# A change to a kernel

A Trainium2 kernel in raw Bass. Each change is traced through the code before it is run; then its result is given, and at the end why.

## The inputs

From the reference program:

~~~python
D_MODEL = 1024
BATCH = 1
SEQ = 256
DEPTH = 1
GRID_W = 64
CTX_LEN = 256
HG_HEADS = 4
HG_DK = 128
HG_DV = 128
GLA_HEADS = 4
GLA_DK = 64
GLA_DV = 128
GLA_GATE_RANK = 16
GLA_GATE_NORM = 16.0
HG_KW = HG_HEADS * HG_DK
HG_VW = HG_HEADS * HG_DV
GLA_KW = GLA_HEADS * GLA_DK
GLA_VW = GLA_HEADS * GLA_DV
D_MIX = HG_VW + GLA_VW
CHUNK = 64
PEER_HEADS = 8
PEER_NKEYS = 128
PEER_EXPERTS = PEER_NKEYS * PEER_NKEYS
PEER_DQ = 256
PEER_TOPK = 16
PEER_BLOCK = 128
ALPHA = (2.0 * DEPTH) ** 0.25
BETA = (8.0 * DEPTH) ** -0.25
EPS = 1e-6
LB_FLOOR = 1e-30
IN_SPLITS = (HG_KW, HG_KW, HG_KW, HG_VW, HG_VW, GLA_KW, GLA_KW, GLA_VW, GLA_VW, GLA_GATE_RANK, GLA_GATE_RANK)
D_IN = sum(IN_SPLITS)
IN_SPLIT_POINTS = [int(p) for p in np.cumsum(IN_SPLITS)[:-1]]
DEPTH_2 = 2
N_META = 16
BLOCK = 128
SSD_HEADS = 8
SSD_HEAD_DIM = 64
SSD_D = SSD_HEADS * SSD_HEAD_DIM
SSD_GROUPS = 2
SSD_STATE = 64
SSD_CONV = 4
SSD_CONV_DIM = SSD_D + 2 * SSD_GROUPS * SSD_STATE
FOX_HEADS = 4
MLA_V = 64
def setup_inputs(seed=0):
    out = dict(first_inputs(seed))
    for name, value in second_inputs(seed + 1).items():
        if name != "x":
            out[name + "_2"] = value
    return out
def setup_inputs(seed=0):
    import zlib
    import numpy as np
    out = dict(_drawn_inputs(seed))
    spreads = {}
    factors = {'ctx': 3.313,
     'c_ctx': 4.581,
     'b_ada': 4.116,
     'w_gk2': 3.457,
     'b_gk': 8.0,
     'hg_norm': 8.0,
     'gla_norm': 8.0,
     'ln_gamma': 2.989,
     'ln_beta': 2.837,
     'conv_b_2': 6.134,
     'd_skip_2': 8.0,
     'ssd_norm_g_2': 7.728,
     'fox_f_b_2': 28.2,
     'mla_q_norm_g_2': 8.0,
     'mla_kv_norm_g_2': 8.0}
    for name, (base, spread) in spreads.items():
        noise = np.random.default_rng([zlib.crc32(name.encode()), seed]).standard_normal(out[name].shape)
        drawn = base * np.exp(spread * noise) if base else spread * noise
        out[name] = __import__('jax').numpy.asarray(drawn.astype(out[name].dtype))
    for name, factor in factors.items():
        out[name] = (out[name] * factor).astype(out[name].dtype)
    return out
~~~

## The kernel

This version passes the check below. Parts that the changes do not touch are left out, as marked.

~~~python
from contextlib import ExitStack
import numpy as np
import concourse.bass as bass
from concourse import mybir
from concourse.alu_op_type import AluOpType as ALU
F32 = mybir.dt.float32
F32R = mybir.dt.float32r
U32 = mybir.dt.uint32
I32 = mybir.dt.int32
ACT = mybir.ActivationFunctionType
AX = mybir.AxisListType
P = 128
D = 1024
KT = D // P
PN = 128
T1 = 256
TC = 512
SLOTS = 4
# ... lines 19 to 32 left out
N_ADA1, N_PROJ1, N_ADA2, N_OUT1, N_WQ = 16, 32, 32, 8, 16
# ... lines 34 to 42 left out
T2 = 272
# ... lines 44 to 47 left out
TILES = [(0, 16), (16, 128), (144, 128)]
# ... lines 49 to 97 left out
    def join(self):
        self.eng.wait_ge(self.sem, self.n)
def constants():
# ... lines 101 to 104 left out
    f["row"] = np.tile(np.arange(P, dtype=np.float32), (P, 1))
    f["row16"] = np.tile(np.arange(16, dtype=np.float32), (P, 1))
    masks = []
    for lev in range(7):
# ... lines 109 to 112 left out
    masks.append(np.eye(P, dtype=np.int32))
# ... lines 114 to 120 left out
def build(nc, io):
    with ExitStack() as ctx:
# ... lines 123 to 125 left out
        def s(name):
            if name not in sems:
                sems[name] = ctx.enter_context(nc.semaphore(name))
            return sems[name]
# ... lines 130 to 147 left out
        ps = ctx.enter_context(nc.psum_tensor("ps", [P, 8, 512], F32))
        def view(off, *dims):
            n = int(np.prod(dims))
            assert off + n <= ARENA
            v = arena[:, off:off + n]
            if len(dims) == 1:
                return v
            names = "abcd"[:len(dims)]
            return v.rearrange("p (" + " ".join(names) + ") -> p " + " ".join(names),
                               **{names[k]: dims[k] for k in range(1, len(dims))})
# ... lines 158 to 163 left out
        ident, ones, row, row16 = cst("ident"), cst("ones"), cst("row"), cst("row16")
        mask = masks[:, :].bitcast(I32).rearrange("p (l t) -> p l t", l=8)
        X = view(0, KT, TC)
# ... lines 167 to 185 left out
        OSQ = view(0, HEADS * T1)
        ORS = view(2048, HEADS * T1)
# ... lines 188 to 193 stand in the diff
        silc, sc1, sc2 = small[:, 40:56], small[:, 56:72], small[:, 76:84]
        lb_, lb1, lbA, lbC, lbt = (small[:, 8 * j:8 * j + 8] for j in range(5))
# ... lines 196 to 198 left out
        silc2 = silc.rearrange("p (k w) -> p k w", w=2)
# ... lines 200 to 203 left out
        ld = [s(f"block_loaded{i}") for i in range(SLOTS)]
        us = [s(f"block_used{i}") for i in range(SLOTS)]
        bank_read = [s(f"bank_read{i}") for i in range(8)]
        def slot(n, cols=None):
            return ring[:, n % SLOTS, :] if cols is None else ring2[:, n % SLOTS, 0:cols]
        def used(eng, n):
            eng.wait_ge(us[n % SLOTS], n // SLOTS + 1)
# ... lines 211 to 216 stand in the diff
        def parts(r, off, *dims):
# ... lines 218 to 225 left out
        TT = view(44032, 3, T1)
# ... lines 227 to 262 left out
        XV = view(14002, 6, T2)
        FQ = view(15634, 2, T2)
        FK = view(16178, 2, T2)
        CQ = view(16722, 3, T2)
        QM = view(17538, 4, T2)
        KM = view(18626, 4, T2)
# ... lines 269 to 272 left out
        AC = view(23058, T2)
        LN_ = view(23330, T2)
        TR = view(23602, 3, P)
        MX = view(23986, 8, T2)
        BI2 = view(26162, 4, T2)
# ... lines 278 to 283 stand in the diff
        YG = view(40034, 4, T2)
        maskq = c2[:, 0:3 * T2].rearrange("p (j t) -> p j t", j=3)
# ... lines 286 to 290 left out
        mxs = sm2[:, 8:16]
        sms = sm2[:, 16:24]
# ... lines 293 to 296 left out
        TURNED = [1, 3, 6, 7, 9, 12]
# ... lines 298 to 356 left out
        def mm(pe, out, lhsT, rhs, start, stop):
            return pe.matmul(out, lhsT, rhs, start=start, stop=stop)
        def fill(pe, b):
            if fills[b]:
                pe.wait_ge(bank_read[b], fills[b])
            fills[b] += 1
# ... lines 363 to 374 left out
        def channel_tile(pe, n, bank, rhs, N):
            fill(pe, bank)
            pe.wait_ge(ld[n % SLOTS], 16 * (n // SLOTS + 1))
            for k in range(KT):
                last = mm(pe, ps[:, bank, 0:N], slot(n)[:, k * P:(k + 1) * P], rhs[:, k, 0:N], k == 0, k == KT - 1)
            last.then_inc(us[n % SLOTS], 1)
        def token_tiles(pe, n, bank0, rhs, tiles, signal):
            for t in range(tiles):
                fill(pe, bank0 + t)
                src = rhs(t)
                for k in range(KT):
                    if t == 0 and k % 2 == 0:
                        pe.wait_ge(ld[(n + k // 2) % SLOTS], 16 * ((n + k // 2) // SLOTS + 1))
                    w = slot(n + k // 2)[:, 512 * (k % 2):512 * (k % 2) + 512]
                    last = mm(pe, ps[:, bank0 + t, :], src(k), w, k == 0, k == KT - 1)
                    if t == tiles - 1 and k % 2 == 1:
# ... lines 391 to 413 stand in the diff
            for j in range(8):
# ... lines 415 to 436 left out
            def gla_tokens(t):
# ... lines 438 to 444 stand in the diff
                    if g % 2 == 0:
                        fill(pe, j // 2)
# ... lines 447 to 516 left out
        def tensor_peer(pe):
# ... lines 518 to 523 left out
            for tt in range(2):
                for b in range(4):
                    bank = 4 - 4 * tt + b
                    fill(pe, bank)
                    pe.wait_ge(s("queries_out"), 4 * b + 4)
                    for w in range(4):
                        hh = 4 * b + w
# ... lines 531 to 533 left out
            for tt in range(2):
                fill(pe, 4 + tt)
                pe.wait_ge(s("choices_ready"), tt + 1)
                for w in range(3):
                    last = pe.transpose(ps[:, 4 + tt, w * P:(w + 1) * P], CH[:, tt, w, :], ident)
                last.then_inc(s("choices_turned"), 1)
            for b in range(2):
# ... lines 541 to 546 stand in the diff
                    for w in range(4):
                        last = mm(pe, ps[:, u, w * P:(w + 1) * P], OH[u][:, 0, w, :],
                                  OH[u][:, 1, w, :], True, True)
                    last.then_inc(s("weights_built"), 1)
# ... lines 551 to 587 left out
            def pair(m, first=False):
# ... lines 589 to 610 left out
        def tensor_layers(pe):
# ... lines 612 to 614 left out
            for L in range(NL):
                def fill2(b):
                    fill(pe, b)
# ... lines 618 to 727 left out
                for tt, (a, n) in enumerate(TILES):
                    fill2(tt)
                    last = mm(pe, ps[0:n, tt, 0:256], CQ[:, 2, a:a + n], slot(pos, SLOT_COLS)[:, 0:256], True, True)
                    last.then_inc(us[pos % SLOTS] if tt == 2 else s("mla_v"), 1)
# ... lines 732 to 740 left out
                for tt, (a, n) in enumerate(TILES):
                    fill2(3 + tt)
                    for j in range(4):
                        last = pe.transpose(ps[0:n, 3 + tt, j * P:(j + 1) * P], XV[:, j, a:a + n], ident)
                    last.then_inc(s("x_turned"), 1)
                for h in range(4):
# ... lines 747 to 771 stand in the diff
                            r = slice(64 * (h % 2), 64 * (h % 2) + 64)
                            for kt, (a, n) in enumerate(TILES):
# ... lines 774 to 798 stand in the diff
                    pe.wait_ge(s("ssd_squares"), L * 2 + (g + 1))
                    for k in range(2):
                        last = mm(pe, ps[:, g, 0:T2], ones, hSQ[:, 2 * g + k, :], k == 0, k == 1)
                    last.then_inc(s("ssd_sums"), 1)
                pe.wait_ge(s("mixed"), L + 1)
                for j in range(8):
# ... lines 805 to 809 left out
                    last.then_inc(us[pos % SLOTS], 1)
# ... lines 811 to 813 left out
        def turn_probs(pe, L, fill2, a_, qt):
            a, n = TILES[qt]
            pe.wait_ge(s("probs_ready"), L * 6 + (3 * a_ + qt + 1))
            for kt in range(qt + 1):
                ka, kn = TILES[kt]
                b = 4 + kt
                fill2(b)
                for h in range(4):
                    last = pe.transpose(ps[0:kn, b, h * P:h * P + n], PB[(3 * a_ + qt) % 2][0:n, h, ka:ka + kn], ident[0:n, 0:n])
                last.then_inc(s("probs_turned"), 1)
# ... lines 824 to 838 left out
        def vector_mixer(ve, dv):
            def bc(ap, n):
                return ap.unsqueeze(len(ap.shape)).to_broadcast([*ap.shape, n])
# ... lines 842 to 844 left out
            ve.nop().then_inc(s("eps_ready"), 1)
# ... lines 846 to 848 left out
            ve.tensor_tensor(lbt, lbp, lbp, ALU.subtract).then_inc(s("lb_steps"), 1)
# ... lines 850 to 857 left out
            dv.join()
# ... lines 859 to 865 stand in the diff
            ve.tensor_scalar(sc1, mod[:, 8:16, :].rearrange("p k w -> p (k w)"), 1.0, None,
                             ALU.add).then_inc(s("scale_ready"), 1)
# ... lines 868 to 877 left out
            ve.nop().then_inc(bank_read[4], 1)
            ve.nop().then_inc(bank_read[5], 1)
# ... lines 880 to 961 left out
            def exponents(lev):
                m = 1 << lev
                buf = AB[lev % 2]
                if lev >= 2:
                    ve.wait_ge(s("scores_ready"), lev - 1)
                Pf1, Pb0 = split(Pf[:, :, 1:T1 + 1], m), split(Pb[:, :, 0:T1], m)
                def mid(p):
                    v = p[:, :, 0:T1].rearrange("p g (b m) -> p g b m", m=2 * m)[:, :, :, m:m + 1]
                    return v.to_broadcast([P, GROUPS, T1 // (2 * m), m])
                (k1, k2), (q1, q2) = split(buf[:, 0], m), split(buf[:, 1], m)
                ve.tensor_tensor(k1, mid(Pf), Pf1[0], ALU.subtract)
                ve.tensor_tensor(k2, Pb0[1], mid(Pb), ALU.subtract)
                ve.tensor_tensor(q1, mid(Pb), Pb0[0], ALU.subtract)
                ve.tensor_tensor(q2, Pf1[1], mid(Pf), ALU.subtract).then_inc(s("level_exponents"), 1)
# ... lines 976 to 983 left out
            def masked(lev):
# ... lines 985 to 994 left out
                for b in range(4):
                    ve.nop().then_inc(bank_read[b0 + b], 1)
            exponents(0)
            exponents(1)
            for j in range(6):
                ve.wait_ge(s("keys_turned"), j + 1)
                d, g = j // 3, 2 * (j % 3)
                dv(ve.tensor_copy(KE[:, d, g:g + 2, :].rearrange("p g t -> p (g t)"), ps[:, j, :]))
# ... lines 1003 to 1009 stand in the diff
                ve.wait_ge(s("states_ready"), j + 1)
                dv(ve.tensor_copy(ST[:, 4 * j:4 * j + 4, :].rearrange("p g v -> p (g v)"), ps[:, b, :]))
                dv.join()
                ve.nop().then_inc(s("states_out"), 1)
                ve.nop().then_inc(bank_read[b], 1)
# ... lines 1015 to 1022 left out
            ve.tensor_tensor(AB[0][:, 0], K[:, 0, :, 0:T1], K[:, 1, :, 0:T1], ALU.add).then_inc(s("level_ready"), 1)
            masked(LEVELS)
            ve.nop().then_inc(s("scores_masked"), 1)
# ... lines 1026 to 1059 left out
        def vector_peer(ve, dv):
            def bc(ap, n):
                return ap.unsqueeze(len(ap.shape)).to_broadcast([*ap.shape, n])
# ... lines 1063 to 1086 left out
            for tt in range(2):
# ... lines 1088 to 1120 left out
                ve.tensor_tensor(g, g, bc(SM[:, tt], 16), ALU.mult).then_inc(s("choices_ready"), 1)
            for tt in range(2):
                ve.wait_ge(s("choices_turned"), tt + 1)
                ve.tensor_copy(TT[:, :, tt * P:(tt + 1) * P], ps[:, 4 + tt, 0:384].rearrange("p (w t) -> p w t", w=3)
                               ).then_inc(s("choices_out"), 1)
            ve.wait_ge(s("choices_out"), 2)
            for tt in range(2):
                ve.nop().then_inc(bank_read[4 + tt], 1)
            def onehots(i, first):
# ... lines 1130 to 1138 stand in the diff
            onehots(0, True)
            with ve.Fori(1, 32) as i:
                onehots(i, False)
            ve.wait_ge(s("weights_copied"), 64)
            def low(c, m, wait=True):
                ve.wait_ge(s("hi_ready"), m * 4 + (c + 1))
                if wait:
                    ve.wait_ge(s("split_products"), m * 4 + (c - 1))
                ve.tensor_tensor(WX1[1][:, c % 2, :], slot(c), WX1[0][:, c % 2, :], ALU.subtract).then_inc(us[c % SLOTS], 1)
            def gate(u, m):
# ... lines 1149 to 1152 left out
                ve.tensor_tensor(GX[1][:, u, :], G32[u], GX[0][:, u, :], ALU.subtract).then_inc(s("gated"), 1)
# ... lines 1154 to 1187 left out
        def vector_layers(ve, dv):
            def bc(ap, n):
                return ap.unsqueeze(len(ap.shape)).to_broadcast([*ap.shape, n])
# ... lines 1191 to 1197 left out
            for L in range(NL):
                def read(*banks):
                    dv.join()
                    for b in banks:
                        ve.nop().then_inc(bank_read[b], 1)
# ... lines 1203 to 1206 left out
                def done(pos):
# ... lines 1208 to 1360 left out
                for tt, (a, n) in enumerate(TILES):
                    ve.wait_ge(s("x_turned"), L * 3 + (tt + 1))
                    dv(ve.tensor_tensor(XD[0:n, tt, :].rearrange("p (h d) -> p h d", h=8),
# ... lines 1364 to 1412 stand in the diff
                                                       in1=maskt[0:n, kt, a:T2], op0=ALU.subtract, op1=ALU.add))
                        dv.join()
# ... lines 1415 to 1425 stand in the diff
                        dv(ve.scalar_tensor_tensor(out=YG[:, k, :], in0=XV[:, k, :], scalar=p2("d_skip")[:, k:k + 1],
                                                   in1=ps[:, 6 + j, 0:T2], op0=ALU.mult, op1=ALU.add))
                    read(6, 7)
# ... lines 1429 to 1440 left out
                ve.wait_ge(s("attended_out"), L * 4 + 4)
                ve.nop().then_inc(s("mixed"), 1)
                for j in range(8):
                    done(AT_OUT + j)
                    dv(ve.scalar_tensor_tensor(out=hY[:, j, :], in0=xT[:, j, :], scalar=ALPHA2, in1=ps[:, j % 4, 0:T2],
                                               op0=ALU.mult, op1=ALU.add))
                    read(j % 4)
                    ve.nop().then_inc(s("y_parts"), 1)
# ... lines 1449 to 1454 stand in the diff
                if n:
# ... lines 1456 to 1461 stand in the diff
            act.wait_ge(s("deviation_ready"), n + 1)
            act.nop().then_inc(bank_read[banks[0]], 1)
            act.nop().then_inc(bank_read[banks[1]], 1)
        def scalar_mixer(act, ac):
# ... lines 1466 to 1468 left out
            act.activation(silc, prm("c"), ACT.Silu).then_inc(s("silu_c"), 1)
# ... lines 1470 to 1472 left out
            act.activation(lbA, lbA, ACT.Ln, scale=2.0 ** LN_SHIFT).then_inc(s("lb_steps"), 1)
# ... lines 1474 to 1478 left out
            for k in range(KT):
                last = act.activation(hT[:, k, T1:TC], C[:, k, T1:TC], ACT.Identity, bias=mod[:, k, 1:2],
                                      scale=scw[:, k, 1:2])
            last.then_inc(s("hT_ready"), 1)
            for j in range(8):
                used(act, N_ADA1 + j)
                act.copy(Z[:, j // 4, j % 4, :], ps[:, j % 4, :]).then_inc(bank_read[j % 4], 1)
            act.wait_ge(bank_read[3], 2)
            def flat(t, d, g0, g1):
                return t[:, d, g0:g1, :].rearrange("p g t -> p (g t)")
            def step(*a, **k):
                ac(act.activation(*a, **k))
                ac.join()
            for d in range(2):
                act.wait_ge(bank_read[5 + 2 * d], 1 + 2 * (d == 0))
                step(flat(LA, d, 0, 6), flat(Z, d, 0, 6), ACT.Abs)
                step(flat(LA, d, 0, 6), flat(LA, d, 0, 6), ACT.Exp, scale=-1.0)
                act.activation(flat(LA, d, 0, 6), flat(LA, d, 0, 6), ACT.Ln, bias=1.0).then_inc(s("gate_ln1p"), 1)
                act.wait_ge(s("gate_diff"), d + 1)
                step(flat(K, d, 0, 4), flat(KX, d, 0, 4), ACT.Exp)
# ... lines 1499 to 1504 stand in the diff
            act.activation(KE[:, 0], KE[:, 0], ACT.Exp).then_inc(ef, 1)
            act.activation(KE[:, 1], PP[:, 1, :, 1, 0:T1], ACT.Exp).then_inc(ef, 1)
# ... lines 1507 to 1513 stand in the diff
            gt = GT.rearrange("p k t -> p (k t)")
# ... lines 1515 to 1519 left out
            for b in range(4):
# ... lines 1521 to 1524 left out
                act.nop().then_inc(bank_read[b], 1)
            norm_scalar(act, 1, C1, SQ1, T1, (4, 5), eps1)
        def scalar_peer(act, ac):
            norm_scalar(act, 2, H2, SQH, T1, (4, 5), eps1)
            act.wait_ge(s("h2_ready"), 1)
            act.copy(HX[0], H2).then_inc(s("h2_parts"), 1)
            n = STREAM1 - N_WQ
            for j in range(16):
                used(act, n + j)
                act.copy(QT[:, j, :], ps[:, j % 4, 0:T1]).then_inc(s("queries_out"), 1)
                act.wait_ge(s("queries_out"), j + 1)
                act.nop().then_inc(bank_read[j % 4], 1)
# ... lines 1537 to 1542 left out
            for b in range(8):
                act.nop().then_inc(bank_read[b], 1)
            for tt in range(2):
# ... lines 1546 to 1558 stand in the diff
                if wait:
                    act.wait_ge(s("hi_used"), m * 4 + (c - 1))
                    act.wait_ge(us[(c - 2) % SLOTS], m + (t0 // 16 + 1 + (c - 2) // SLOTS))
                act.copy(WX1[0][:, c % 2, :], slot(c)).then_inc(s("hi_ready"), 1)
            def gelu(u, m, n_up):
# ... lines 1564 to 1566 left out
                act.copy(GX[0][:, u, :], G32[u]).then_inc(s("gated_hi"), 1)
# ... lines 1568 to 1592 left out
        def scalar_layers(act, ac):
            act.wait_ge(s("eps2_ready"), 1)
            for L in range(NL):
                def read(*banks):
                    ac.join()
                    for b in banks:
                        act.nop().then_inc(bank_read[b], 1)
# ... lines 1600 to 1603 left out
                def done(pos):
# ... lines 1605 to 1686 left out
                act.activation(LN_[0:64, :], LN_[0:64, :], ACT.Ln, bias=1.0).then_inc(s("rows_ln"), 1)
# ... lines 1688 to 1694 left out
                act.nop().then_inc(s("z_gates"), 1)
                n_out = 0
                for a_ in range(2):
                    for qt, (a, n) in enumerate(TILES):
                        nk, pb = a + n, PB[(3 * a_ + qt) % 2]
                        act.wait_ge(s("attn_exponents"), L * 6 + (3 * a_ + qt + 1))
                        act.activation(pb[0:n, :, 0:nk], pb[0:n, :, 0:nk], ACT.Exp).then_inc(s("attn_exps"), 1)
# ... lines 1702 to 1717 stand in the diff
                for g in range(2):
                    act.wait_ge(s("ssd_sums"), L * 2 + (g + 1))
                    act.activation(CRS[:, g, :], ps[:, g, 0:T2], ACT.Sqrt, bias=eps2, scale=1.0 / 256
# ... lines 1721 to 1726 left out
        def probs_out(act, L, a_, qt, n_out):
            a, n = TILES[qt]
            for kt in range(qt + 1):
                kn = TILES[kt][1]
                n_out += 1
                act.wait_ge(s("probs_turned"), L * 12 + n_out)
                act.copy(PT[a_][0:kn, kt, :, a:a + n], ps[0:kn, 4 + kt, :].rearrange("p (h q) -> p h q", h=4)[:, :, 0:n]
                         ).then_inc(s("probs_out"), 1)
                act.wait_ge(s("probs_out"), L * 12 + n_out)
                act.nop().then_inc(bank_read[4 + kt], 1)
            return n_out
        def pool_mixer(pool):
            pool.wait_ge(s("hT_ready"), 2)
            for k in range(KT):
                last = pool.tensor_copy(by_cols(hP[:, k, :]), to_cols(hT[:, k, 0:T1]))
            last.then_inc(s("hT_ready"), 1)
            pool.wait_ge(s("queries_decayed"), 2)
            pool.wait_ge(s("states_ready"), 3)
# ... lines 1745 to 1750 stand in the diff
            tensor_peer(pe)
# ... lines 1752 to 1763 left out
            scalar_layers(act, ac)
# ... lines 1765 to 1770 stand in the diff
        a = np.asarray(a).reshape(-1, a.shape[-1] // P, P)
# ... lines 1772 to 1864 left out
~~~

## The check

Each version is built for the chip and then run in the instruction-level simulator with its race detector on. The run must end, and the outputs must be finite and agree with the reference within bounds. A version can fail by a data race, a semaphore race, a deadlock, NaN or inf, wrong values, a read of memory that it has not written, or a refusal by the build. The simulator fills memory that was never written with NaN and refuses most reads of bytes that still belong to an earlier tile.

## Change 1, to the kernel above

~~~diff
--- before.py
+++ after.py
@@ -188,6 +188,7 @@
         ON = view(4096, HEADS, T1)
         MIX = view(10240, 8, T1)
         AXT = view(18464, KT, T1)
+        MR = view(41984, 2, 4 * P)
         Y1 = view(12288, KT, T1)
         C1 = view(14336, KT, T1)
         SQ1 = view(16384, KT, T1)
@@ -211,6 +212,7 @@
         W = view(0, T1, PN)
         H2 = in_arena("h2", 30720, [P, KT, T1], F32)[:, :, :]
         OH = [view(41984 + 1024 * b, 2, 4, PN) for b in range(2)]
+        DIF = [view(37888 + 512 * b, 4, PN) for b in range(2)]
         GEL = [view(41984 + 256 * b, T1) for b in range(2)]
         gated32 = in_arena("gated32", 42496, [P, 2, T1], F32)
         G32 = [gated32[:, b, :] for b in range(2)]
@@ -278,6 +280,7 @@
         PB = [view(27250 + 1088 * b, 4, T2) for b in range(2)]
         PT = [view(29426 + 3264 * b, 3, 4, T2) for b in range(2)]
         EB = [view(35954 + 1088 * b, 4, T2) for b in range(2)]
+        SE = [EB[0], EB[1], PB[1]]
         CSQ = view(38130, 3, T2)
         CRS = view(38946, 2, T2)
         KR = view(39490, 2, T2)
@@ -391,23 +394,32 @@
                         last.then_inc(us[(n + k // 2) % SLOTS], 1)
                 if t < tiles - 1:
                     last.then_inc(s(signal), 1)
-        def modulation_tiles(pe, n, count, bank):
+        def modulation_tiles(pe, n, count, bank, row_banks, done):
             base = n // SLOTS
-            fill(pe, bank)
-            with pe.Fori(0, count // SLOTS) as i:
-                for b in range(SLOTS):
-                    pe.wait_ge(ld[b], i * 16 + (base * 16 + 16))
-                    for k in range(KT):
-                        last = mm(pe, ps[:, bank, bass.ds(i * (2 * SLOTS) + 2 * b, 2)],
-                                  slot(b)[:, k * P:(k + 1) * P], silc2[:, k, :], k == 0, k == KT - 1)
-                    last.then_inc(us[b], 1)
+            for b in (bank, *row_banks):
+                fill(pe, b)
+            with pe.Fori(0, count // (2 * SLOTS)) as i:
+                for u in range(2):
+                    for b in range(SLOTS):
+                        pe.wait_ge(ld[b], i * 32 + (base * 16 + 16 * u + 16))
+                        for k in range(KT):
+                            last = mm(pe, ps[0:2, row_banks[u], b * P:(b + 1) * P], silc2[:, k, :],
+                                      slot(b)[:, k * P:(k + 1) * P], k == 0, k == KT - 1)
+                        last.then_inc(us[b], 1)
+                for u in range(2):
+                    pe.wait_ge(s("mod_rows"), i * 2 + (done + u + 1))
+                    pe.wait_ge(s("silu_c"), 1)
+                    for b in range(SLOTS):
+                        last = mm(pe, ps[:, bank, bass.ds(i * (4 * SLOTS) + 2 * (SLOTS * u + b), 2)],
+                                  MR[0:2, u, b * P:(b + 1) * P], ident[0:2, 0:2], True, True)
+                    last.then_inc(s("mod_turned"), 1)
         def tensor_mixer(pe):
             pe.wait_ge(s("small_loaded"), 80)
             pe.wait_ge(s("x_loaded"), 32)
             norm = norm_sums(pe, 0, X, SQ, TC, (4, 5))
             next(norm)
             pe.wait_ge(s("silu_c"), 1)
-            modulation_tiles(pe, 0, N_ADA1, 0)
+            modulation_tiles(pe, 0, N_ADA1, 0, (1, 2), 0)
             next(norm, None)
             n = N_ADA1
             pe.wait_ge(s("hT_ready"), 3)
@@ -438,7 +450,7 @@
                 return lambda k: hP[:, k, t * P:(t + 1) * P] if t < 2 else hT[:, k, t * P:(t + 1) * P]
             token_tiles(pe, n, 0, gla_tokens, 4, "v_tiles")
             n += 4
-            modulation_tiles(pe, n, N_ADA2, 6)
+            modulation_tiles(pe, n, N_ADA2, 6, (4, 5), N_ADA1 // SLOTS)
             for d in range(2):
                 for g in range(GROUPS):
                     j = d * GROUPS + g
@@ -541,6 +553,8 @@
                 fill(pe, b)
             def weights(i, first):
                 for u in range(2):
+                    if u == 0:
+                        pe.wait_ge(s("first_onehots"), i + 1)
                     pe.wait_ge(s("onehots_ready"), i * 2 + (u + 1))
                     if not first:
                         pe.wait_ge(s("weights_copied"), i * 2 + (u - 1))
@@ -747,25 +761,42 @@
                     fill2(h)
                     mm(pe, ps[:, h, 0:T2], ident[0:64, 32 + h:33 + h].to_broadcast([64, P]), AC[0:64, :], True, True
                        ).then_inc(s("fox_rows"), 1)
-                for a_ in range(2):
-                    pe.wait_ge(s("attn_inputs"), L * 2 + (a_ + 1))
-                    for qt, (a, n) in enumerate(TILES):
-                        nk = a + n
-                        for h in range(4):
-                            fill2(h)
-                            if a_ == 0:
-                                r = slice(64 * (h % 2), 64 * (h % 2) + 64)
-                                last = mm(pe, ps[0:n, h, 0:nk], FQ[r, h // 2, a:a + n], FK[r, h // 2, 0:nk], True, True)
-                            else:
-                                last = mm(pe, ps[0:n, h, 0:nk], QM[0:96, h, a:a + n], KM[0:96, h, 0:nk], True, True)
-                        last.then_inc(s("logits_ready"), 1)
-                        if qt > 0:
-                            turn_probs(pe, L, fill2, a_, qt - 1)
-                    turn_probs(pe, L, fill2, a_, 2)
+                def logits(step):
+                    a_, (a, n) = step // 3, TILES[step % 3]
+                    nk = a + n
+                    for h in range(4):
+                        fill2(h)
+                        if a_ == 0:
+                            r = slice(64 * (h % 2), 64 * (h % 2) + 64)
+                            last = mm(pe, ps[0:n, h, 0:nk], FQ[r, h // 2, a:a + n], FK[r, h // 2, 0:nk], True, True)
+                        else:
+                            last = mm(pe, ps[0:n, h, 0:nk], QM[0:96, h, a:a + n], KM[0:96, h, 0:nk], True, True)
+                    last.then_inc(s("logits_ready"), 1)
+                pe.wait_ge(s("attn_inputs"), L + 1)
+                logits(0)
+                logits(1)
+                for step in range(6):
+                    if step < 4:
+                        logits(step + 2)
+                    turn_probs(pe, L, fill2, step // 3, step % 3)
+                def ssd_rows(g):
+                    for h in range(4):
+                        fill2(h)
+                        hh = 4 * g + h
+                        mm(pe, ps[:, h, 0:T2], ident[0:64, hh:hh + 1].to_broadcast([64, P]), AC[0:64, :], True, True)
+                def ssd_product(g, kt):
+                    a, n = TILES[kt]
+                    fill2(4 + kt % 2)
+                    r = slice(64 * g, 64 * g + 64)
+                    mm(pe, ps[0:n, 4 + kt % 2, a:T2], XV[r, 4, a:a + n], XV[r, 5, a:T2], True, True
+                       ).then_inc(s("ssd_products"), 1)
+                ssd_rows(0)
+                ssd_product(0, 0)
+                ssd_product(0, 1)
                 for a_ in range(2):
                     v = (FV, MV)[a_]
                     for pair in range(2):
-                        b = 4 + 2 * a_ + pair
+                        b = 6 + pair
                         fill2(b)
                         pe.wait_ge(s("probs_out"), L * 12 + 6 * (a_ + 1))
                         for h in (2 * pair, 2 * pair + 1):
@@ -774,25 +805,24 @@
                                 last = mm(pe, ps[r, b, a:T2], v[0:n, kt, h * 64:(h + 1) * 64], PT[a_][0:n, kt, h, a:T2],
                                           kt == 0, kt == 2)
                         last.then_inc(s("attended"), 1)
+                    if a_ == 0:
+                        ssd_product(0, 2)
                 for g in range(2):
-                    for h in range(4):
-                        fill2(h)
-                        hh = 4 * g + h
-                        mm(pe, ps[:, h, 0:T2], ident[0:64, hh:hh + 1].to_broadcast([64, P]), AC[0:64, :], True, True)
-                    for kt, (a, n) in enumerate(TILES):
-                        fill2(4 + kt % 2)
-                        r = slice(64 * g, 64 * g + 64)
-                        mm(pe, ps[0:n, 4 + kt % 2, a:T2], XV[r, 4, a:a + n], XV[r, 5, a:T2], True, True
-                           ).then_inc(s("ssd_products"), 1)
+                    if g:
+                        ssd_product(1, 0)
+                        ssd_product(1, 1)
+                        ssd_product(1, 2)
                     fill2(6)
                     fill2(7)
                     for kt, (a, n) in enumerate(TILES):
+                        if g == 0 and kt == 2:
+                            ssd_rows(1)
                         pe.wait_ge(s("ssd_weights"), L * 6 + (3 * g + kt + 1))
                         for h in range(4):
                             hh = 4 * g + h
                             r = slice(64 * (h % 2), 64 * (h % 2) + 64)
                             last = pe.matmul(ps[r, 6 + h // 2, a:T2], XD[0:n, kt, hh * 64:(hh + 1) * 64],
-                                             EB[(3 * g + kt) % 2][0:n, h, a:T2], start=kt == 0, stop=kt == 2)
+                                             SE[kt][0:n, h, a:T2], start=kt == 0, stop=kt == 2)
                         last.then_inc(s("ssd_outputs"), 1)
                 for g in range(2):
                     fill2(g)
@@ -859,7 +889,7 @@
             dv(ve.tensor_scalar(lb1, lb_, -1.0, 1.0, ALU.mult, ALU.add))
             ve.tensor_scalar(lbA, lb_, LB_FLOOR, None, ALU.max).then_inc(s("lb_steps"), 1)
             norm_vector(ve, dv, 0, X, C, TC, (4, 5))
-            used(ve, N_ADA1 - 1)
+            ve.wait_ge(s("mod_turned"), N_ADA1 // SLOTS)
             ve.tensor_tensor(mod[:, 0:16, :], ps[:, 0, 0:32].rearrange("p (j w) -> p j w", w=2),
                              bc(prm("b_ada")[:, 0:16], 2), ALU.add).then_inc(bank_read[0], 1)
             ve.wait_ge(bank_read[0], 1)
@@ -1003,7 +1033,7 @@
                 dv.join()
                 ve.nop().then_inc(s("turned_out"), 1)
                 ve.nop().then_inc(bank_read[j], 1)
-            used(ve, N_ADA1 + N_PROJ1 + N_ADA2 - 1)
+            ve.wait_ge(s("mod_turned"), (N_ADA1 + N_ADA2) // SLOTS)
             ve.tensor_tensor(mod[:, 16:48, :], ps[:, 6, 0:64].rearrange("p (j w) -> p j w", w=2),
                              bc(prm("b_ada")[:, 16:48], 2), ALU.add).then_inc(bank_read[6], 1)
             for j, b in enumerate((6, 7, 0)):
@@ -1130,9 +1160,11 @@
                 for u in range(2):
                     if not first:
                         ve.wait_ge(s("weights_built"), i * 2 + (u - 1))
+                    if u == 1:
+                        ve.tensor_tensor(OH[1][:, 0, :, :], row.unsqueeze(1).to_broadcast([P, 4, PN]),
+                                         TT[:, 0, bass.ds(i * 8 + 4, 4)].unsqueeze(2).to_broadcast([P, 4, PN]), ALU.is_equal)
                     for w in range(4):
                         t = i * 8 + (4 * u + w)
-                        ve.tensor_scalar(OH[u][:, 0, w, :], row, TT[:, 0, bass.ds(t, 1)], None, ALU.is_equal)
                         last = ve.tensor_scalar(OH[u][:, 1, w, :], row, TT[:, 1, bass.ds(t, 1)], TT[:, 2, bass.ds(t, 1)],
                                                 ALU.is_equal, ALU.mult)
                     last.then_inc(s("onehots_ready"), 1)
@@ -1364,49 +1396,64 @@
                                         ps[0:n, 3 + tt, :].rearrange("p (h d) -> p h d", h=8),
                                         bc(TR[0:n, tt, 64:72], 64), ALU.mult))
                 read(3, 4, 5)
-                for a_ in range(2):
-                    if a_ == 0:
+                def exponents(step):
+                    a_, qt = step // 3, step % 3
+                    a, n = TILES[qt]
+                    if step == 0:
                         ve.wait_ge(s("fox_rows"), L * 4 + 4)
                         dv(ve.tensor_copy(BI2[:, :, :], ps[:, 0:4, 0:T2]))
                         read(0, 1, 2, 3)
-                    ve.nop().then_inc(s("attn_inputs"), 1)
-                    for qt, (a, n) in enumerate(TILES):
-                        nk, pb = a + n, PB[(3 * a_ + qt) % 2]
-                        b3 = [n, 4, nk]
-                        m_ = maskq[0:n, qt, 0:nk].unsqueeze(1).to_broadcast(b3)
-                        if a_ == 0:
-                            dv(ve.tensor_tensor(EB[1][0:n, :, 0:nk], m_, BI2[0:n, :, 0:nk], ALU.subtract))
-                            dv.join()
-                            dv(ve.tensor_tensor(EB[0][0:n, :, 0:nk], EB[1][0:n, :, 0:nk], bc(TR[0:n, qt, 32:36], nk), ALU.add))
-                            m_, scale = EB[0][0:n, :, 0:nk], 64.0 ** -0.5
-                        else:
-                            scale = 96.0 ** -0.5
+                        ve.nop().then_inc(s("attn_inputs"), 1)
+                    nk, pb = a + n, PB[step % 2]
+                    b3 = [n, 4, nk]
+                    m_ = maskq[0:n, qt, 0:nk].unsqueeze(1).to_broadcast(b3)
+                    if a_ == 0:
+                        dv(ve.tensor_tensor(EB[1][0:n, :, 0:nk], m_, BI2[0:n, :, 0:nk], ALU.subtract))
                         dv.join()
-                        ve.wait_ge(s("logits_ready"), L * 6 + (3 * a_ + qt + 1))
-                        if 3 * a_ + qt >= 2:
-                            ve.wait_ge(s("probs_turned"), L * 12 + TURNED[3 * a_ + qt - 2])
-                        dv(ve.scalar_tensor_tensor(out=pb[0:n, :, 0:nk], in0=ps[0:n, 0:4, 0:nk], scalar=scale,
-                                                   in1=m_, op0=ALU.mult, op1=ALU.add))
-                        read(0, 1, 2, 3)
-                        dv(ve.tensor_reduce(mxs[0:n, 0:4], pb[0:n, :, 0:nk], AX.X, ALU.max))
-                        dv.join()
-                        ve.tensor_tensor(pb[0:n, :, 0:nk], pb[0:n, :, 0:nk], bc(mxs[0:n, 0:4], nk), ALU.subtract
-                                         ).then_inc(s("attn_exponents"), 1)
-                        ve.wait_ge(s("attn_exps"), L * 6 + (3 * a_ + qt + 1))
-                        dv(ve.tensor_reduce(sms[0:n, 0:4], pb[0:n, :, 0:nk], AX.X, ALU.add))
-                        dv.join()
-                        dv(ve.reciprocal(sms[0:n, 0:4], sms[0:n, 0:4]))
-                        dv.join()
-                        ve.tensor_tensor(pb[0:n, :, 0:nk], pb[0:n, :, 0:nk], bc(sms[0:n, 0:4], nk), ALU.mult
-                                         ).then_inc(s("probs_ready"), 1)
+                        dv(ve.tensor_tensor(EB[0][0:n, :, 0:nk], EB[1][0:n, :, 0:nk], bc(TR[0:n, qt, 32:36], nk), ALU.add))
+                        m_, scale = EB[0][0:n, :, 0:nk], 64.0 ** -0.5
+                    else:
+                        scale = 96.0 ** -0.5
+                    dv.join()
+                    ve.wait_ge(s("logits_ready"), L * 6 + (step + 1))
+                    if step >= 2:
+                        ve.wait_ge(s("probs_turned"), L * 12 + TURNED[step - 2])
+                    dv(ve.scalar_tensor_tensor(out=pb[0:n, :, 0:nk], in0=ps[0:n, 0:4, 0:nk], scalar=scale,
+                                               in1=m_, op0=ALU.mult, op1=ALU.add))
+                    read(0, 1, 2, 3)
+                    if step:
+                        ve.wait_ge(s("attn_exponents"), L * 6 + step)
+                    dv(ve.tensor_reduce(mxs[0:n, 0:4], pb[0:n, :, 0:nk], AX.X, ALU.max))
+                    dv.join()
+                    ve.tensor_tensor(pb[0:n, :, 0:nk], pb[0:n, :, 0:nk], bc(mxs[0:n, 0:4], nk), ALU.subtract
+                                     ).then_inc(s("attn_exponents"), 1)
+                def normalise(step):
+                    a, n = TILES[step % 3]
+                    nk, pb = a + n, PB[step % 2]
+                    ve.wait_ge(s("attn_exps"), L * 6 + (step + 1))
+                    if step:
+                        ve.wait_ge(s("probs_ready"), L * 6 + step)
+                    dv(ve.tensor_reduce(sms[0:n, 0:4], pb[0:n, :, 0:nk], AX.X, ALU.add))
+                    dv.join()
+                    dv(ve.reciprocal(sms[0:n, 0:4], sms[0:n, 0:4]))
+                    dv.join()
+                    ve.tensor_tensor(pb[0:n, :, 0:nk], pb[0:n, :, 0:nk], bc(sms[0:n, 0:4], nk), ALU.mult
+                                     ).then_inc(s("probs_ready"), 1)
+                exponents(0)
+                for step in range(1, 6):
+                    exponents(step)
+                    normalise(step - 1)
+                normalise(5)
                 for g in range(2):
-                    for kt, (a, n) in enumerate(TILES):
-                        e = EB[(3 * g + kt) % 2]
+                    def decays(kt):
+                        a, n = TILES[kt]
+                        e = SE[kt]
                         ve.wait_ge(s("ssd_products"), L * 6 + (3 * g + kt + 1))
-                        if 3 * g + kt >= 2:
-                            ve.wait_ge(s("ssd_outputs"), L * 6 + (3 * g + kt - 1))
+                        if g:
+                            ve.wait_ge(s("ssd_outputs"), L * 6 + (kt + 1))
                         else:
                             ve.wait_ge(s("probs_ready"), L * 6 + 6)
+                            ve.wait_ge(s("probs_turned"), L * 12 + 12)
                         for h in range(4):
                             dv(ve.scalar_tensor_tensor(out=e[0:n, h, a:T2], in0=ps[0:n, h, a:T2],
                                                        scalar=TR[0:n, kt, 4 * g + h:4 * g + h + 1],
@@ -1415,11 +1462,20 @@
                         ve.nop().then_inc(s("ssd_exponents"), 1)
                         if kt == 2:
                             read(0, 1, 2, 3)
+                    def weigh(kt):
+                        a, n = TILES[kt]
+                        e = SE[kt]
                         ve.wait_ge(s("ssd_exps"), L * 6 + (3 * g + kt + 1))
                         dv(ve.tensor_tensor(e[0:n, :, a:T2], e[0:n, :, a:T2],
                                             ps[0:n, 4 + kt % 2, a:T2].unsqueeze(1).to_broadcast([n, 4, T2 - a]), ALU.mult))
                         read(4 + kt % 2)
                         ve.nop().then_inc(s("ssd_weights"), 1)
+                    decays(0)
+                    decays(1)
+                    weigh(0)
+                    decays(2)
+                    weigh(1)
+                    weigh(2)
                     ve.wait_ge(s("ssd_outputs"), L * 6 + (3 * g + 3))
                     for j in range(2):
                         k = 2 * g + j
@@ -1449,6 +1505,14 @@
                 norm(1)
                 ffn(1, AT_FFN2)
                 norm(2)
+        def modulation_rows(act, n, groups, total, row_banks):
+            for i in groups:
+                used(act, n + SLOTS * i + SLOTS - 1)
+                act.copy(MR[0:2, i % 2, :], ps[0:2, row_banks[i % 2], :]).then_inc(s("mod_rows"), 1)
+            if groups[-1] == total - 1:
+                act.wait_ge(s("mod_rows"), total + (N_ADA1 // SLOTS if n else 0))
+                for b in row_banks:
+                    act.nop().then_inc(bank_read[b], 1)
         def norm_scalar(act, n, c, sq, T, banks, eps, scale=1.0 / D):
             for h in range(2):
                 act.wait_ge(s("centred"), 2 * n + h + 1)
@@ -1456,6 +1520,8 @@
                     act.wait_ge(s("var_ready"), n)
                 act.activation(sq[:, 4 * h:4 * h + 4, 0:T], c[:, 4 * h:4 * h + 4, 0:T], ACT.Square
                                ).then_inc(s("squares_ready"), 1)
+            if n == 0:
+                modulation_rows(act, 0, range(N_ADA1 // SLOTS), N_ADA1 // SLOTS, (1, 2))
             act.wait_ge(s("var_ready"), n + 1)
             act.activation(RS[:, 0:T], ps[:, banks[1], 0:T], ACT.Sqrt, bias=eps, scale=scale
                            ).then_inc(s("deviation_ready"), 1)
@@ -1499,6 +1565,8 @@
                 step(flat(Z, d, 0, 4), flat(Z, d, 0, 4), ACT.Abs)
                 step(flat(Z, d, 0, 4), flat(Z, d, 0, 4), ACT.Exp, scale=-1.0)
                 act.activation(flat(Z, d, 0, 4), flat(Z, d, 0, 4), ACT.Ln, bias=1.0).then_inc(s("gate_ln1p"), 1)
+            n, total = N_ADA1 + N_PROJ1, N_ADA2 // SLOTS
+            modulation_rows(act, n, [0], total, (4, 5))
             act.wait_ge(s("prefix_ready"), 1)
             act.wait_ge(s("end_exponents"), 1)
             ef = s("end_decays")
@@ -1507,7 +1575,10 @@
             act.activation(QE[:, 0], PP[:, 0, :, 0, 1:T1 + 1], ACT.Exp).then_inc(ef, 1)
             act.wait_ge(s("end_exponents"), 2)
             act.activation(QE[:, 1], QE[:, 1], ACT.Exp).then_inc(ef, 1)
+            modulation_rows(act, n, [1], total, (4, 5))
             for lev in range(LEVELS):
+                if lev == 2:
+                    modulation_rows(act, n, range(2, total), total, (4, 5))
                 act.wait_ge(s("level_exponents"), lev + 1)
                 buf = AB[lev % 2].rearrange("p a g t -> p (a g t)")
                 act.activation(buf, buf, ACT.Exp).then_inc(s("level_decays"), 1)
@@ -1546,13 +1617,26 @@
                 act.wait_ge(s("pair_exponents"), tt + 1)
                 act.activation(CH[:, tt, 2], CH[:, tt, 2], ACT.Exp).then_inc(s("pair_exps"), 1)
             act.wait_ge(s("choices_turned"), 2)
-            def copies(i):
-                for u in range(2):
-                    act.wait_ge(s("weights_built"), i * 2 + (u + 1))
-                    act.copy(W[:, bass.ds(i * 8 + 4 * u, 4), :].rearrange("p t n -> p (t n)"), ps[:, u, :]
-                             ).then_inc(s("weights_copied"), 1)
-            with act.Fori(0, 32) as i:
-                copies(i)
+            def copy(i, u):
+                act.wait_ge(s("weights_built"), i * 2 + (u + 1))
+                act.copy(W[:, bass.ds(i * 8 + 4 * u, 4), :].rearrange("p t n -> p (t n)"), ps[:, u, :]
+                         ).then_inc(s("weights_copied"), 1)
+            def distance(i, v):
+                act.wait_ge(s("distances"), i * 2 + (v + 1))
+                act.activation(OH[0][:, 0, :, :], DIF[v], ACT.Relu, bias=1.0, scale=-1.0
+                               ).then_inc(s("first_onehots"), 1)
+            distance(0, 0)
+            def batches(i):
+                copy(2 * i, 0)
+                distance(i, 1)
+                copy(2 * i, 1)
+                copy(2 * i + 1, 0)
+            with act.Fori(0, 15) as i:
+                batches(i)
+                distance(i + 1, 0)
+                copy(2 * i + 1, 1)
+            batches(15)
+            copy(31, 1)
             t0 = 16 * (STREAM1 // SLOTS)
             def high(c, m, wait=True):
                 act.wait_ge(ld[c % SLOTS], m * 16 + (t0 + 16 * (1 + c // SLOTS)))
@@ -1702,16 +1786,19 @@
                         if qt or a_:
                             n_out = probs_out(act, L, a_ if qt else 0, qt - 1 if qt else 2, n_out)
                 n_out = probs_out(act, L, 1, 2, n_out)
-                for j in range(4):
+                def attended(j):
                     act.wait_ge(s("attended"), L * 4 + (j + 1))
-                    act.copy(MX[:, 4 + j, :], ps[:, 4 + j, 0:T2]).then_inc(s("attended_out"), 1)
+                    act.copy(MX[:, 4 + j, :], ps[:, 6 + j % 2, 0:T2]).then_inc(s("attended_out"), 1)
                     act.wait_ge(s("attended_out"), L * 4 + (j + 1))
-                    read(4 + j)
+                    read(6 + j % 2)
                 for g in range(2):
                     for kt, (a, n) in enumerate(TILES):
                         act.wait_ge(s("ssd_exponents"), L * 6 + (3 * g + kt + 1))
-                        e = EB[(3 * g + kt) % 2][0:n, :, a:T2]
+                        e = SE[kt][0:n, :, a:T2]
                         act.activation(e, e, ACT.Exp).then_inc(s("ssd_exps"), 1)
+                        if g == 0 and kt > 0:
+                            attended(2 * kt - 2)
+                            attended(2 * kt - 1)
                     act.wait_ge(s("ssd_gated"), L * 2 + (g + 1))
                     act.activation(hSQ[:, 2 * g:2 * g + 2, :], YG[:, 2 * g:2 * g + 2, :], ACT.Square
                                    ).then_inc(s("ssd_squares"), 1)
@@ -1745,6 +1832,22 @@
             pool.wait_ge(s("outputs_ready"), 1)
             pool.dma_start(AXT, io["xT"]).then_inc(s("ax_loaded"), 16)
             pool.wait_ge(s("ax_loaded"), 16)
+        def pool_peer(pool):
+            pool.wait_ge(s("choices_out"), 2)
+            def squares(i, v, wait=True):
+                if wait:
+                    pool.wait_ge(s("first_onehots"), i * 2 + (v - 1))
+                d = DIF[v]
+                pool.tensor_tensor(d, row.unsqueeze(1).to_broadcast([P, 4, PN]),
+                                   TT[:, 0, bass.ds(i * 16 + 8 * v, 4)].unsqueeze(2).to_broadcast([P, 4, PN]),
+                                   ALU.subtract).then_inc(s("differences"), 1)
+                pool.wait_ge(s("differences"), i * 2 + (v + 1))
+                pool.tensor_tensor(d, d, d, ALU.mult).then_inc(s("distances"), 1)
+            squares(0, 0, False)
+            squares(0, 1, False)
+            with pool.Fori(1, 16) as i:
+                squares(i, 0)
+                squares(i, 1)
         @block.tensor
         def _(pe):
             tensor_mixer(pe)
@@ -1765,6 +1868,7 @@
         @block.gpsimd
         def _(pool):
             pool_mixer(pool)
+            pool_peer(pool)
 ARENA = 44992
 def host_layout(i):
     def chan(a):
~~~

### Trace

1. Hunks in order.
- MR: arena 41984–43008, two [P,512] halves.
- DIF: 37888–38912. SE: [EB0, EB1, PB1].
- `modulation_tiles`: operands swapped, row banks (1,2) or (4,5), `mod_rows`, `mod_turned`.
- PE peer `weights`: waits `first_onehots`.
- PE layers: logits run two steps ahead; ssd products and rows are moved; attended uses banks 6 and 7.
- Vector: `mod_turned` waits; OH[1][:,0] in one instruction; attention split into `exponents`/`normalise`, SSD into `decays`/`weigh`.
- ACT: `modulation_rows`, `distance`, interleaved copies, moved `attended`. Pool: `pool_peer`.

2. Modulation shapes. `silc2[:, k, :]` is [128,2] and the slot [128,128], so the output is ps[0:2, bank, 128 columns]. Four groups fill one 2 KiB bank. Each group's start clears only written-bits, and each group is complete before the next starts, so no partial sum is lost (the Trainium skill's PSUM page: `first_mm` clears bits, not data). The turning matmul takes [2,128] and ident[0:2,0:2], giving [128,2] at column `i*16 + 2*(4u+b)`. With 16 tiles, i=0..1 covers 0..31; with 32 tiles, i=0..3 covers 0..63. Those are the columns Vector reads.

3. Counts. Load waits: `i*32 + base*16 + 16u + 16`; for base 0 they are 16,32,48,64, one per pass of a slot. `mod_rows` gives 4 in ADA1; PE waits 1,2 then 3,4. ADA2 starts with done=4: waits 5,6 up to 11,12. `mod_turned` ends at 4 and 12, matching `N_ADA1 // SLOTS` and `(N_ADA1 + N_ADA2) // SLOTS`.

4. Can MR or a row bank be overwritten early? PE refills row bank u only after waiting for that group's `mod_rows`. ACT rewrites MR[u] for group i+2 after `used(...)`, whose us[3] increment comes from a PE matmul issued behind the matmuls that read MR[u]. The Trainium skill's TensorE page says MATMULs complete in program order. The order holds.

5. Bank credits. `fill` is called for three banks; Vector releases bank 0 or 6, and ACT releases the two row banks after `mod_rows` reaches 4 or 12. One credit each. The absolute wait `bank_read[5 + 2 * d]` precedes ACT's extra release of bank 5 in ACT's own program, so it cannot be met by it.

6. Does ADA2 hang? ACT copies group 0 after the gates, group 1 after the end exponents, groups 2–7 before level 2. PE must finish ADA2 before keys and scores. `exponents(2)` alone waits for `scores_ready`; levels 0 and 1 wait for no scores. ACT therefore gets to groups 2–7 without needing PE beyond ADA2. The earlier readers of banks 4 and 5, and the mixer's arena near 41984, are in lines left out. In ADA1, PE's first norm part precedes the tiles and ACT's squares precede the rows, so that part runs.

7. Is the new one-hot exact? Pool forms row − index, squares it; ACT forms Relu(1 − d²). The indices matched integer `row` by equality before, so d² is an integer up to 16129 and the result is exactly 0 or 1. Operands are SBUF, which Pool can access. Pool's second instruction waits for `differences`.

8. Peer counters, with batch k=2i+v. Distances are awaited at k+1 and `first_onehots` rises to k+1; PE waits i+1 for its batch i. Pool rewriting DIF[v] waits k−1, so batch k−2 has been consumed. ACT writes OH[0][:,0] for batch 1 after copy(0,0), where weights_built≥1; for batch 2 after copy(1,0), where it is ≥3. Middle, i=7: copy(14,0), batch 15, copy(14,1), copy(15,0), batch 16, copy(15,1). Last: batches(15), then copy(31,1); 64 copies and 32 distances in all. PE batch 2 waits for copy(1,0), already before distance(1,0), so no cycle.

9. Vector's OH[1][:,0] write comes after weights_built≥2i, which frees batch i−1's u=1, and the later `onehots_ready` increment follows it on the same FIFO engine. For u=0 Vector no longer writes [:,0], so no two engines write those bytes. DIF's earlier tenants are not printed; Pool's wait for choices_out≥2 comes behind both choice transposes and both pair exponentials.

10. Attention. PE order: logits 0,1,2, turn 0, logits 3, turn 1, 4, turn 2, 5, turn 3, 4, 5. Vector: exponents 0,1, normalise 0, exponents 2, normalise 1 and so on. Exponents 2 needs turned≥1, met by turn 0; exponents 3 needs 3, met by turn 1 after probs_ready 2, which normalise(1) supplies beforehand. Turn 1's bank 4 refill needs `probs_out` of step 0, which ACT does after exp 1. Exponents 4 and 5 need 6 and 7, likewise available. PB[step%2] is free each time.

11. What did the removed second `attn_inputs` wait cover? Vector's QM/KM writes precede the remaining nop, with `read` joining first. ACT's earlier work is ahead of attn_exps 1, and logits(3) follows turn 0, which waits on probs_ready 1. mxs and sms reuse is guarded by the `attn_exponents` and `probs_ready` self-waits.

12. SSD, g=0. Banks: product 0 in 4, product 1 in 5, attended 0,1 in 6,7, product 2 in 4 after weigh(0). Vector runs decays 0,1, weigh 0, decays 2. ACT runs exp 0, exp 1, attended 0,1, exp 2, attended 2,3. PE's second attended pair needs ACT's first releases; `fill2(6)` and `fill2(7)` for SSD need attended 2 and 3; exp 2 needs only product 2. No cycle. ssd_rows(1) refills banks 0–3 after decays(2)'s `read`.

13. g=1. Product(1,2) refills bank 4 and so needs weigh(0) of g=1; that needs products 4 and 5 and ACT's exp 4, none of which needs product(1,2). `ssd_outputs` L*6+kt+1 frees SE[kt]. SE[2]=PB[1] was last read by turn 5, covered by probs_turned≥12; the next layer's exponents(1) comes after Vector's own ssd_outputs wait. Whether hSQ overlaps PB[1] is not printed. MX[:,4+j] reads bank 6+j%2, where pair j%2 wrote.

14. Weighing. No printed line shows a fault. The riskiest new access is PB[1] as the third SSD buffer, closed by `ve.wait_ge(s("probs_turned"), L * 12 + 12)` and the `ssd_outputs` waits; next is ADA2's dependence on ACT, closed by the copies placed before level 2. Hidden arena neighbours of MR, DIF and PB[1] remain the residual risk. The forecast is that the version will pass.

Verdict before the run: it passes the check (chance of passing: 78 in 100).

### Result

The version passed the check.

## Why change 1 passed

A near version was refused by the build:

~~~text
ValueError: I-10246 (InstTensorCopy): ins[0], tensor 'ps', is in PSUM, which the Pool engine (nc.gpsimd) cannot read or write, and the compiler refuses it. Issue this instruction on nc.vector or nc.scalar, or give it a tensor in SBUF
  line 1857, in build: @block.gpsimd
  line 1859, in _: pool_mixer(pool)
  line 1813, in pool_mixer: pool_modulation(pool, 0, N_ADA1, (1, 2), 0)
  line 1808, in pool_modulation: pool.tensor_copy(MR[0:2, i % 2, :], ps[0:2, row_banks[i % 2], :]).then_inc(s("mod_rows"), 1)
~~~

From that version to this one (the hunks that bear on the fault; 6 others are left out):

~~~diff
--- before.py
+++ after.py
@@ -1501,4 +1506,12 @@
                 ffn(1, AT_FFN2)
                 norm(2)
+        def modulation_rows(act, n, groups, total, row_banks):
+            for i in groups:
+                used(act, n + SLOTS * i + SLOTS - 1)
+                act.copy(MR[0:2, i % 2, :], ps[0:2, row_banks[i % 2], :]).then_inc(s("mod_rows"), 1)
+            if groups[-1] == total - 1:
+                act.wait_ge(s("mod_rows"), total + (N_ADA1 // SLOTS if n else 0))
+                for b in row_banks:
+                    act.nop().then_inc(bank_read[b], 1)
         def norm_scalar(act, n, c, sq, T, banks, eps, scale=1.0 / D):
             for h in range(2):
@@ -1508,4 +1521,6 @@
                 act.activation(sq[:, 4 * h:4 * h + 4, 0:T], c[:, 4 * h:4 * h + 4, 0:T], ACT.Square
                                ).then_inc(s("squares_ready"), 1)
+            if n == 0:
+                modulation_rows(act, 0, range(N_ADA1 // SLOTS), N_ADA1 // SLOTS, (1, 2))
             act.wait_ge(s("var_ready"), n + 1)
             act.activation(RS[:, 0:T], ps[:, banks[1], 0:T], ACT.Sqrt, bias=eps, scale=scale
@@ -1551,4 +1566,6 @@
                 step(flat(Z, d, 0, 4), flat(Z, d, 0, 4), ACT.Exp, scale=-1.0)
                 act.activation(flat(Z, d, 0, 4), flat(Z, d, 0, 4), ACT.Ln, bias=1.0).then_inc(s("gate_ln1p"), 1)
+            n, total = N_ADA1 + N_PROJ1, N_ADA2 // SLOTS
+            modulation_rows(act, n, [0], total, (4, 5))
             act.wait_ge(s("prefix_ready"), 1)
             act.wait_ge(s("end_exponents"), 1)
@@ -1559,5 +1576,8 @@
             act.wait_ge(s("end_exponents"), 2)
             act.activation(QE[:, 1], QE[:, 1], ACT.Exp).then_inc(ef, 1)
+            modulation_rows(act, n, [1], total, (4, 5))
             for lev in range(LEVELS):
+                if lev == 2:
+                    modulation_rows(act, n, range(2, total), total, (4, 5))
                 act.wait_ge(s("level_exponents"), lev + 1)
                 buf = AB[lev % 2].rearrange("p a g t -> p (a g t)")
@@ -1803,18 +1823,9 @@
                 act.nop().then_inc(bank_read[4 + kt], 1)
             return n_out
-        def pool_modulation(pool, n, count, row_banks, done):
-            for i in range(count // SLOTS):
-                used(pool, n + SLOTS * i + SLOTS - 1)
-                pool.tensor_copy(MR[0:2, i % 2, :], ps[0:2, row_banks[i % 2], :]).then_inc(s("mod_rows"), 1)
-            pool.wait_ge(s("mod_rows"), done + count // SLOTS)
-            for b in row_banks:
-                pool.nop().then_inc(bank_read[b], 1)
         def pool_mixer(pool):
-            pool_modulation(pool, 0, N_ADA1, (1, 2), 0)
             pool.wait_ge(s("hT_ready"), 2)
             for k in range(KT):
                 last = pool.tensor_copy(by_cols(hP[:, k, :]), to_cols(hT[:, k, 0:T1]))
             last.then_inc(s("hT_ready"), 1)
-            pool_modulation(pool, N_ADA1 + N_PROJ1, N_ADA2, (4, 5), N_ADA1 // SLOTS)
             pool.wait_ge(s("queries_decayed"), 2)
             pool.wait_ge(s("states_ready"), 3)
~~~

The easiest break is the evacuation of the new row products. PE leaves them in `ps[0:2, row_banks[i % 2], :]`; they must reach `MR` in SBUF before they can be the stationary operand of the turning matmul. The near version issued that copy as `pool.tensor_copy(MR[0:2, i % 2, :], ps[0:2, row_banks[i % 2], :])`. The message names `ins[0], tensor 'ps'` in PSUM, which the Pool engine cannot read. The Trainium skill's PSUM page states the same rule: GpSimd cannot touch PSUM. This version issues `act.copy(MR[0:2, i % 2, :], ps[0:2, row_banks[i % 2], :])`, and ScalarE may read PSUM. The deciding rule is in both the message and the skill page.

Moving the copy to ACT's in-order stream makes placement matter. PE's ADA2 tiles come before its key and score work, so PE stalls until ACT supplies `mod_rows`. ACT copies group 0 after the gates, group 1 after the end exponents, and groups 2 to 7 under `if lev == 2:`, ahead of that level's `level_exponents` wait. Among the exponent levels only those with `lev >= 2` wait for `scores_ready`, so ACT reaches every copy without needing a score. Copies placed after that wait would likely deadlock (not run). The new Pool code, `pool_peer`, uses only SBUF operands: `DIF`, `row` and `TT`.

On a chip. No chip run of this version is shown, and a pass in the simulator leaves that open.

The trace in hindsight. Step 6 settled the placement: every ADA2 row copy precedes ACT's level 2 wait, so PE is released before scores are needed. One wording there is false: "`exponents(2)` alone waits for `scores_ready`"; the code is `if lev >= 2`, so every level from 2 waits, and the conclusion stands. Step 7 tested Pool's operands for the one-hots, but no step stated why ACT may evacuate the row banks. The pass settles, for the simulator, the doubts about hidden neighbours: `MR` and earlier users of banks 4 and 5 (step 6), `DIF`'s earlier tenants (step 9), `hSQ` against `PB[1]` (step 13). Step 11's order of QM/KM writes also rested partly on left-out lines.

To carry over. When a matmul's result must return to SBUF as an operand, check that the engine copying it can read PSUM (VectorE or ScalarE, never GpSimd). Then check that each copy stands in that engine's stream before any wait that depends on the matmul's consumer.
